# A change to a kernel

A Trainium2 kernel in raw Bass. Each change is traced through the code before it is run; then its result is given, and at the end why.

## The inputs

From the reference program:

~~~python
D_MODEL = 1024
BATCH = 1
SEQ = 128
DEPTH = 2
DEC_BATCH = 1
DEC_SEQ = 1024
PAST_LEN = 128
GRID_W = 64
N_EVEN = (DEPTH + 1) // 2
N_ODD = DEPTH // 2
ATT_WIDTH = D_MODEL // 2
POOL_WIDTH = D_MODEL - ATT_WIDTH
ATT_HEADS = 4
ATT_DH = ATT_WIDTH // (2 * ATT_HEADS)
ATT_DV = 2 * ATT_DH
Q_BLOCK = 128
ROPE_BASE = 10000.0
POOL_WINDOWS = (2, 4, 8, 16)
POOL_GROUP = POOL_WIDTH // len(POOL_WINDOWS)
GLA_HEADS = 4
GLA_DK_TOTAL = D_MODEL // 2
GLA_DV_TOTAL = D_MODEL
GLA_DK = GLA_DK_TOTAL // GLA_HEADS
GLA_DV = GLA_DV_TOTAL // GLA_HEADS
GATE_RANK = 16
GATE_TEMP = 16.0
CHUNK = 64
ODD_IN = 2 * GLA_DK_TOTAL + 2 * GLA_DV_TOTAL + 2 * GATE_RANK
FFN_HIDDEN = ((8 * D_MODEL + 3 * 256 - 1) // (3 * 256)) * 256
EPS = 1e-6
kernel_name = "hybrid_diffattn_pool_gla_prefix_dit_step"
F32 = jnp.float32
_drawn_inputs = setup_inputs
def setup_inputs(seed: int = 0) -> dict:
    key = jax.random.key(seed)
    ks = jax.random.split(key, 32)
    def nrm(k, shape, scale):
        return jax.random.normal(k, shape, F32) * scale
    D = D_MODEL
    return {
        "x_prompt": nrm(ks[0], (BATCH, SEQ, D), 1.0),
        "x_sample": nrm(ks[1], (DEC_BATCH, DEC_SEQ, D), 1.0),
        "c": nrm(ks[2], (DEC_BATCH, D), 1.0),
        "cache_attn_k": nrm(ks[3], (DEC_BATCH, N_EVEN, PAST_LEN, ATT_HEADS, 2, ATT_DH), 1.0),
        "cache_attn_v": nrm(ks[4], (DEC_BATCH, N_EVEN, PAST_LEN, ATT_HEADS, ATT_DV), 1.0),
        "state_gla": nrm(ks[5], (DEC_BATCH, N_ODD, 2, GLA_HEADS, GLA_DK, GLA_DV), 0.5),
        "c_ctx": nrm(ks[6], (D,), 1.0),
        "norm1_g": 1.0 + nrm(ks[7], (DEPTH, D), 0.05),
        "norm2_g": 1.0 + nrm(ks[8], (DEPTH, D), 0.05),
        "w_mod": nrm(ks[9], (DEPTH, D, 6 * D), 0.5 * D ** -0.5),
        "b_mod": nrm(ks[10], (DEPTH, 6 * D), 0.02),
        "w_in_even": nrm(ks[11], (N_EVEN, D, 3 * ATT_WIDTH + POOL_WIDTH), D ** -0.5),
        "lam_params": nrm(ks[12], (N_EVEN, 4, ATT_DH), 0.1),
        "subln_g": 1.0 + nrm(ks[13], (N_EVEN, ATT_WIDTH), 0.05),
        "w_pool": nrm(ks[14], (N_EVEN, len(POOL_WINDOWS), POOL_GROUP, POOL_GROUP), POOL_GROUP ** -0.5),
        "pool_scale": 1.0 + nrm(ks[15], (N_EVEN, POOL_WIDTH), 0.1),
        "w_out_even": nrm(ks[16], (N_EVEN, D, D), D ** -0.5),
        "w_in_odd": nrm(ks[17], (N_ODD, D, ODD_IN), D ** -0.5),
        "w_gate_up": nrm(ks[18], (N_ODD, 2, GATE_RANK, GLA_DK_TOTAL), GATE_RANK ** -0.5),
        "b_gate": nrm(ks[19], (N_ODD, 2, GLA_DK_TOTAL), 0.1),
        "gla_norm_g": 1.0 + nrm(ks[20], (N_ODD, GLA_DV_TOTAL), 0.05),
        "w_out_odd": nrm(ks[21], (N_ODD, GLA_DV_TOTAL, D), GLA_DV_TOTAL ** -0.5),
        "w_ffn_in": nrm(ks[22], (DEPTH, D, 2 * FFN_HIDDEN), D ** -0.5),
        "w_ffn_out": nrm(ks[23], (DEPTH, FFN_HIDDEN, D), FFN_HIDDEN ** -0.5),
        "final_g": 1.0 + nrm(ks[24], (D,), 0.05),
    }
def setup_inputs(seed=0):
    import zlib
    import numpy as np
    out = dict(_drawn_inputs(seed))
    spreads = {}
    factors = {'cache_attn_k': 5.096,
     'cache_attn_v': 4.338,
     'state_gla': 8.0,
     'lam_params': 3.79,
     'subln_g': 3.496,
     'pool_scale': 2.696,
     'gla_norm_g': 5.919,
     'norm2_g': 2.883}
    for name, (base, spread) in spreads.items():
        noise = np.random.default_rng([zlib.crc32(name.encode()), seed]).standard_normal(out[name].shape)
        drawn = base * np.exp(spread * noise) if base else spread * noise
        out[name] = jnp.asarray(drawn.astype(out[name].dtype))
    for name, factor in factors.items():
        out[name] = (out[name] * factor).astype(out[name].dtype)
    return out
~~~

## The kernel

This version passes the check below. Parts that the changes do not touch are left out, as marked.

~~~python
from contextlib import ExitStack
import concourse.bass as bass
from concourse import mybir
F32 = mybir.dt.float32
F32R = mybir.dt.float32r
U32 = mybir.dt.uint32
ALU = mybir.AluOpType
ACT = mybir.ActivationFunctionType
AX_X = mybir.AxisListType.X
P = 128
D = 1024
KT = D // P
# ... lines 13 to 15 left out
NC = 3
CW = T // NC
# ... lines 18 to 31 left out
PADW = PAD + CTX + 2 * PAD + LAT + PAD
# ... lines 33 to 43 left out
def build(nc, inp, out):
    base = (nc.sbuf_base + 63) // 64 * 64
    def at(name, shape, dtype, offset):
        return nc.alloc_sbuf_tensor_at(name, shape, dtype, offset=base + offset)
    XB = 4 * KT * T
    C0 = 6656
    HH0, HL0, X0, W0 = C0, C0 + XB, C0 + 2 * XB, C0 + 3 * XB
# ... lines 51 to 62 left out
    ones = const("ones", [P, P])
# ... lines 64 to 114 left out
    def scale_columns(dve, n):
        kind = (SCALE1, SCALE2)[n % 2]
        dve.scalar_tensor_tensor(out=amod[:, n], in0=mod[:, n // 2, kind * KT:(kind + 1) * KT, :], scalar=1.0,
                                 in1=gnorm[:, n].unsqueeze(2).broadcast_to([P, KT, 2]), op0=ALU.add, op1=ALU.mult)
    mod_flat = mod[:].rearrange("p l m v -> p (l m) v")
    bmod_flat = bmod[:].rearrange("p l m -> p (l m)")
    class ModulationBeside:
        def __init__(self, sem, k, ps, offset, small, m0, tiles, scales=(), junk=None):
            self.m0, self.tiles, self.scales = m0, tiles, scales
            self.wmt = [at(f"wmt{k}_{j}", [P, D], F32, offset + j * 4 * D) for j in range(2)]
            self.silu_row = at(f"silu_row{k}", [P, 2, D], F32, offset + 8 * D)
            self.acc = at(f"macc{k}", [P, 4, 2], F32, small)
            assert tiles % 4 == 0 and max(small + 32, offset + 16 * D) <= END
            self.row_in, self.row_silu = sem("row_in"), sem("row_silu")
            self.wmt_in, self.wmt_used = [sem(f"wmt_in{j}") for j in range(2)], sem("wmt_used")
            self.mod_taken = sem("mod_taken")
            if ps is None:
                self.unused = at(f"munused{k}", [P, D], F32, junk)[:]
            else:
                self.unused = ps[:, 6:8].rearrange("p b n -> p (b n)")
# ... lines 135 to 143 left out
        def multiply(self, dve, n):
# ... lines 145 to 154 left out
            if n % 4 == 3:
                group = slice(self.m0 + n - 3, self.m0 + n + 1)
                dve.wait_ge(self.wmt_used, 2 * n + 2)
                dve.tensor_tensor(mod_flat[:, group], self.acc[:], bmod_flat[:, group].unsqueeze(2).broadcast_to([P, 4, 2]),
                                  ALU.add).then_inc(self.mod_taken, 1)
        def finish(self, dve):
            if self.scales:
                dve.wait_ge(self.mod_taken, self.tiles // 4)
            for n in self.scales:
                scale_columns(dve, n)
    def product(pe, acc, w_hi, w_lo, in_hi, in_lo, first, last, resumed=False):
        pe.matmul(acc, w_hi, in_hi, start=first, stop=False, skip_group_check=resumed)
# ... lines 167 to 178 stand in the diff
            added = 0
            self.place, self.adds = {}, {}
            for e, (ft, c) in enumerate(order):
                if c in self.adds:
                    added += 1
                self.adds[c] = added
                self.place[ft, c] = (e, None if self.first(ft, c) else added - 1)
        def first(self, ft, c):
# ... lines 187 to 195 stand in the diff
            if a is None or (ft, c) in self.order[len(self.order) - self.direct:]:
                return
# ... lines 198 to 204 stand in the diff
            mm = pe.matmul(bank, ones[:], self.stat[:, c], start=True, stop=not direct)
# ... lines 206 to 212 stand in the diff
            self.power(act, c)
        def logarithm(self, act, c, bank):
            act.wait_ge(self.averaged, c + 1)
            act.activation(self.stat[:, c], bank, ACT.Ln, bias=eps[:], scale=1.0 / D).then_inc(self.logged, 1)
        def power(self, act, c):
            act.wait_ge(self.logged, c + 1)
            act.activation(self.stat[:, c], self.stat[:, c], ACT.Exp, scale=-0.5).then_inc(self.rooted, 1)
        def scale(self, dve, c, kk):
            if kk == 0:
                dve.wait_ge(self.rooted, c + 1)
            for cols, v in pieces[c]:
                loc = slice(cols.start - c * CW, cols.stop - c * CW)
                last = dve.scalar_tensor_tensor(out=hl_f32[:, kk, cols], in0=x[:, kk, cols], scalar=amod[:, self.n, kk, v:v + 1],
                                                in1=self.stat[:, c, loc], op0=ALU.mult, op1=ALU.mult)
            last.then_inc(self.scaled, 1)
        def high_part(self, act, c, kk):
            act.wait_ge(self.scaled, KT * c + kk + 1)
            for cols, v in pieces[c]:
                last = act.activation(hh[:, kk, cols], hl_f32[:, kk, cols], ACT.Identity,
                                      bias=mod[:, self.layer, self.shift * KT + kk, v:v + 1])
            last.then_inc(self.high, 1)
        def low_part(self, dve, c, kk):
            dve.wait_ge(self.high, KT * c + kk + 1)
            for cols, v in pieces[c]:
                last = dve.scalar_tensor_tensor(out=hl[:, kk, cols], in0=hl_f32[:, kk, cols],
                                                scalar=mod[:, self.layer, self.shift * KT + kk, v:v + 1],
                                                in1=hh[:, kk, cols].bitcast(F32), op0=ALU.add, op1=ALU.subtract)
            last.then_inc(self.low, 1)
        def scale_final(self, dve, c, kk):
            if kk == 0:
                dve.wait_ge(self.rooted, c + 1)
            dve.scalar_tensor_tensor(out=hl_f32[:, kk, cs[c]], in0=x[:, kk, cs[c]], scalar=gnorm[:, self.n, kk:kk + 1],
                                     in1=self.stat[:, c], op0=ALU.mult, op1=ALU.mult).then_inc(self.scaled, 1)
# ... lines 246 to 253 left out
    class FirstGlaHead:
        def __init__(self):
            TB = 4 * T
            self.q_t = at("first_q_t", [P, 2, T], F32, W0 + 16 * TB)
            self.qk = at("first_qk", [P, 2, T], F32, W0 + 18 * TB)
            self.k_t = at("first_k_t", [P, 2, T], F32, W0 + 2 * TB)
            self.decay = at("first_decay", [P, 2, NCHUNK], F32, W0 + 20 * TB + 16 * P)
# ... lines 261 to 265 left out
        def load(self, sp):
            for dst, j, done in ((self.q_t, 6, self.sums_in), (self.qk, 0, self.qk_in)):
                sp.dma_start(dst[:], gla_dram[j:j + 2].rearrange("m p t -> p m t")).then_inc(done, 16)
# ... lines 269 to 290 left out
    class OddProjection:
# ... lines 292 to 298 left out
        def __init__(self, sem, k, ps, w_dram, ffn):
            self.ps, self.w_dram, self.ffn, self.norm = ps, w_dram, ffn, None
            WB = 4 * D
            o = W0
            self.raw = [at(f"oraw{k}_{j}", [P, D], F32, o + j * WB) for j in range(2)]
            self.ex_raw = at(f"exraw{k}", [P, KT * DH], F32, o + 2 * WB)
            self.ex_hi = at(f"exhi{k}", [P, KT, DH], F32R, o + 2 * WB + 4 * KT * DH)
            self.ex_lo = at(f"exlo{k}", [P, KT, DH], F32R, o + 2 * WB + 8 * KT * DH)
            self.whi = at(f"owhi{k}", [P, self.NB, KT, P], F32R, W0 + 6 * WB)
            self.wlo = at(f"owlo{k}", [P, self.NB, KT, P], F32R, W0 + 10 * WB)
            o = W0 + 14 * WB
            self.turn = at(f"turn{k}", [P, 2, T], F32, o)
            self.turn_flat = self.turn[:].rearrange("p j t -> p (j t)")
            self.gd = at(f"gd{k}", [DH, T], F32, o + 8 * T)
            self.up = at(f"up{k}", [48, HEADS, P], F32, o + 12 * T)
            assert 12 * T + 4 * HEADS * P <= 4 * WB
            o = W0 + 18 * WB
            self.mods = ModulationBeside(lambda name: sem("odd_" + name), f"{k}_odd", None, o, o + 20 * D, 8 * KT, 24, (3,), junk=o + 16 * D)
            self.z = at(f"z{k}", [P, 2, T], F32, X0)
            self.soft = at(f"soft{k}", [P, 2, T], F32, X0 + 8 * T)
            self.decay_sum = at(f"decay_sum{k}", [P, 2, T], F32, X0 + 16 * T)
            self.scan_mask = at(f"scan_mask{k}", [P, T], F32, X0 + 24 * T)
            self.w_in = [sem(f"ow_in{j}") for j in range(2)]
            self.w_high, self.w_low, self.used_part = sem("ow_high"), sem("ow_low"), sem("used_part")
            self.copied, self.silu_out = sem("copied"), sem("silu_out")
            self.tile_out, self.sums_out = [sem(f"tile_out{j}") for j in range(2)], sem("sums_out")
            self.extra_in, self.extra_high_done, self.extra_low_done = sem("extra_in"), sem("extra_high"), sem("extra_low")
            self.extra_mm, self.extra_out = sem("extra_mm"), sem("extra_out")
            self.up_in, self.mask_in, self.spilled = sem("up_in"), sem("mask_in"), sem("spilled")
            self.z_done, self.z_out = sem("z_done"), sem("z_out")
            self.soft_step, self.gate_sum, self.scanned = sem("soft_step"), sem("gate_sum"), sem("scanned")
            self.head = first_gla_head
            self.head.begin(sem)
# ... lines 332 to 344 left out
        def sync(self, sp):
# ... lines 346 to 377 left out
            for c in range(NC):
                sp.wait_ge(self.ffn["added"], self.ffn["before_last"] + KT * (c + 1))
# ... lines 380 to 424 left out
        def scalar(self, act):
# ... lines 426 to 435 left out
            def softplus(h):
# ... lines 437 to 442 left out
                act.activation(self.soft[:], self.soft[:], ACT.Ln, bias=ones[:, 0:1]).then_inc(self.soft_step, 1)
# ... lines 444 to 480 left out
        def tensor(self, pe, mean_bank):
# ... lines 482 to 491 left out
            def first_pair():
                pe.wait_ge(self.extra_low_done, 1)
                pe.wait_ge(self.ffn["added"], self.ffn["before_last"] + NC * KT)
# ... lines 495 to 551 left out
        def vector(self, dve):
            def gate_sums(h):
# ... lines 554 to 560 left out
                dve.tensor_tensor_scan(self.decay_sum[:, 0], self.scan_mask[:], self.z[:, 0], 0.0, ALU.mult,
                                       ALU.add).then_inc(self.scanned, 1)
                dve.tensor_tensor_scan(self.decay_sum[:, 1, ::-1], self.scan_mask[:], self.z[:, 1, ::-1], 0.0, ALU.mult,
                                       ALU.add).then_inc(self.scanned, 1)
# ... lines 565 to 609 left out
    class OutWeights:
        place = (0, 1, 2, 1, 2, 0, 1, 2)
        tile_ahead = {3: 1, 4: 2, 5: 0, 6: 3, 7: 4}
        def __init__(self, name, w_dram, raw_off, first_off, over_raw_in=False):
            self.over_raw_in = over_raw_in
            def sem(what):
                semaphores.append(nc.alloc_semaphore(f"{name}_{what}"))
                return semaphores[-1]
            WB = 4 * D
            self.w_dram = w_dram
            self.raw = [at(f"{name}_raw{j}", [P, D], F32, raw_off + j * WB) for j in range(2)]
            off = [first_off, W0 + 18 * WB, W0 + 20 * WB]
            self.whi = [at(f"{name}_whi{j}", [P, KT, P], F32R, off[j]) for j in range(3)]
            self.wlo = [at(f"{name}_wlo{j}", [P, KT, P], F32R, off[j] + WB) for j in range(3)]
            self.w_in, self.w_high, self.w_low = [sem(f"w_in{j}") for j in range(2)], sem("w_high"), sem("w_low")
# ... lines 625 to 639 left out
    class LastHead:
# ... lines 641 to 644 left out
        def __init__(self, o_tok, esum, ss, rinv, oscale, half):
            self.o_tok, self.esum, self.ss, self.rinv, self.oscale, self.half = o_tok, esum, ss, rinv, oscale, half
            self.blocks = (range(0, 4), range(4, 8), range(8, 9))
# ... lines 648 to 651 left out
        def bank(self, b):
# ... lines 653 to 655 left out
        def scales(self, pool):
# ... lines 657 to 661 left out
            pool.tensor_scalar(self.oscale, self.oscale, 1.0 / P, EPS, ALU.mult, ALU.add).then_inc(self.scale_step, 1)
# ... lines 663 to 671 left out
        def turn(self, pe, b):
# ... lines 673 to 676 left out
            for j, t in enumerate(self.blocks[b]):
                mm = pe.transpose(self.bank(b)[:, j * P:(j + 1) * P], self.o_tok[:, t], ident[:])
            mm.then_inc(self.turned, 1)
        def high(self, act, b):
            act.wait_ge(self.turned, b + 1)
            act.activation(o_hi[HEADS - 1][:, self.cols(b)], self.bank(b), ACT.Copy,
                           scale=subg[:, HEADS - 1:HEADS]).then_inc(self.o_high, 1)
        def low(self, dve, b):
            dve.wait_ge(self.o_high, b + 1)
            dve.scalar_tensor_tensor(out=o_lo[HEADS - 1][:, self.cols(b)], in0=self.bank(b), scalar=subg[:, HEADS - 1:HEADS],
# ... lines 687 to 698 left out
    class LastGlaHead:
# ... lines 700 to 704 left out
        def __init__(self, o_tok, ss, rstd, half):
            self.o_tok, self.ss, self.rstd, self.half = o_tok, ss, rstd, half
            self.blocks = (range(0, 4), range(4, 8), range(8, 9))
# ... lines 708 to 714 left out
        def scales(self, pool):
            pool.tensor_scalar(self.rstd, self.ss, DK_SCALE * DK_SCALE / (2 * P), EPS, ALU.mult, ALU.add).then_inc(self.rooted, 1)
# ... lines 717 to 720 left out
        def turn(self, pe, b):
            j, blocks, cols, bank = self.part(b)
# ... lines 723 to 726 left out
            for i, t in enumerate(blocks):
                mm = pe.transpose(bank[:, i * P:(i + 1) * P], self.o_tok[:, t, j * P:(j + 1) * P], ident[:])
            mm.then_inc(self.turned, 1)
        def finish(self, dve, b):
            j, blocks, cols, bank = self.part(b)
            tile = self.first + j
            dve.wait_ge(self.turned, b + 1)
            dve.scalar_tensor_tensor(out=hl_f32[:, tile, cols], in0=bank, scalar=vnorm[:, tile:tile + 1],
                                     in1=hh_f32[:, tile, cols], op0=ALU.mult, op1=ALU.mult).then_inc(self.finished, 1)
        def high(self, act, b):
            j, blocks, cols, bank = self.part(b)
            act.wait_ge(self.finished, b + 1)
            act.activation(hh[:, self.first + j, cols], hl_f32[:, self.first + j, cols], ACT.Copy).then_inc(self.o_high, 1)
        def low(self, dve, b):
            j, blocks, cols, bank = self.part(b)
# ... lines 742 to 756 left out
    def trunk(layer, weights, residual, in_hi, in_lo, first_mod, MODS, scales=(), odd=None, result=None, pending=None):
        s, sem, ps, k = stage()
        N = FFN_PAIRS
        LAST = KT - 2
        with s:
            WB = 4 * D
            raw_in = at(f"raw_in{k}", [P, 2, 2 * D], F32, W0)
            wi_hi = at(f"wi_hi{k}", [P, 2, 2, KT, P], F32R, W0 + 6 * WB)
            wi_lo = at(f"wi_lo{k}", [P, 2, 2, KT, P], F32R, W0 + 10 * WB)
            wo_hi = at(f"wo_hi{k}", [P, 2, 2, KT // 2, P], F32R, W0 + 14 * WB)
            wo_lo = at(f"wo_lo{k}", [P, 2, 2, KT // 2, P], F32R, W0 + 16 * WB)
            wo_raw = at(f"wo_raw{k}", [P, 2, 2, KT // 2, P], F32, W0 + 16 * WB)
            s_hi = at(f"s_hi{k}", [P, 4, KT // 2, P], F32R, W0 + 2 * WB)
            s_lo = at(f"s_lo{k}", [P, 4, KT // 2, P], F32R, W0 + 4 * WB)
            s_raw = at(f"s_raw{k}", [P, 4, KT // 2, P], F32, W0 + 4 * WB)
            o = W0 + 18 * WB
            hid = at(f"hid{k}", [P, 2, NC, CW], F32, o)
            homes = ([o + 8 * T + 4 * CW * j for j in range(8)] + [W0 + 8 * WB + 4 * CW * j for j in range(5)]
                     + [W0 + 12 * WB + 4 * CW * j for j in range(5)])
# ... lines 776 to 780 left out
            order = [(m, c) for m in range(LAST) for c in range(NC)] + [(m, c) for c in range(NC) for m in (LAST, LAST + 1)]
            norm = Seam(sem, k, "mid", W0 + 4 * WB, order, 2 * layer + 1, layer, SHIFT2)
            mods = ModulationBeside(sem, k, None, W0 + 14 * WB, o + 4 * WB, first_mod, MODS, scales, junk=W0 + (10 if weights.over_raw_in else 2) * WB)
            MOD_AHEAD = pending.mods_ahead if pending is not None else 0
            place = {v: e for e, v in enumerate(order)}
# ... lines 786 to 789 left out
            if pending is not None:
                pending.begin(lambda name: sem("pending_" + name), ps)
            late = pending.late if pending is not None else ()
# ... lines 793 to 814 left out
            wsum, tsum = sem("wsum"), sem("tsum")
            made, silu_done, hid_done, fac_high, fac_low = sem("made"), sem("silu_done"), sem("hid_done"), sem("fac_high"), sem("fac_low")
            out_acc, added = sem("out_acc"), sem("added")
            f_in, f_out = inp["w_ffn_in"][layer], inp["w_ffn_out"][layer]
            L = N - 1
            BL = N_ITEMS * L
            closing = [(ft, c) for c in range(NC) for ft in range(KT)]
            end_bank = [ps[:, b, 0:CW] for b in (4, 0, 5)]
            x_final = lambda c, ft: BL + KT * c + ft + 1
            y_out = sem("y_out")
            if odd is not None:
                odd = OddProjection(sem, k, ps, odd, dict(win_low=win_low, made=made, out_acc=out_acc, added=added, before_last=BL))
# ... lines 827 to 833 stand in the diff
                def stream(g):
                    sp.dma_start(x[:, 2 * g:2 * g + 2], residual[:, 2 * g:2 * g + 2]).then_inc(x_in[g], 16)
                def load_in(i, t):
                    if weights.over_raw_in and isinstance(i, int):
                        if t == 0:
                            sp.wait_ge(weights.w_low, KT)
                        else:
                            sp.wait_ge(multiplied, NC * LAST)
                    sp.dma_start(raw_in[:, t], f_in[t]).then_inc(first_in[t], 16)
                def load_unit(i, t, ab):
                    wait(sp, win_low, i, 4, 2 * t + ab - 1)
# ... lines 845 to 855 left out
                if pending is None:
# ... lines 857 to 886 left out
                if odd is not None:
                    odd.sync(sp)
                    return
                for c in range(NC):
                    for g in range(KT // 2):
                        sp.wait_ge(tail.scaled, KT * c + 2 * g + 2)
# ... lines 893 to 895 left out
            def _(act):
# ... lines 897 to 923 left out
                def silu(i, n, t, c, bank):
                    wait(act, made, i, 12, bank[0] + 1)
                    if n == 0:
                        wait(act, fac_low, i, 9, 0)
                    act.activation(hid[:, t, c], ps[:, bank[0] % 4, 0:CW], ACT.Silu).then_inc(silu_done, 1)
# ... lines 929 to 947 left out
                def square_final(c, ft):
                    act.wait_ge(added, x_final(c, ft))
                    tail.square(act, ft, c)
# ... lines 951 to 969 left out
                if pending is None:
# ... lines 971 to 973 left out
                if pending is not None:
# ... lines 975 to 977 left out
                if pending is not None:
# ... lines 979 to 991 left out
                norm.root(act, 0, mean_bank[0])
# ... lines 993 to 998 left out
                norm.root(act, 1, mean_bank[1])
# ... lines 1000 to 1002 left out
                norm.root(act, 2, mean_bank[2])
# ... lines 1004 to 1028 left out
                if odd is not None:
                    odd.extra_high(act)
# ... lines 1031 to 1033 left out
                tail.root(act, 0, end_bank[0])
                silu(L, 5, 1, 2, (10,))
                if odd is not None:
                    for kk in range(4):
                        tail.high_part(act, 0, kk)
                    tail.high_part(act, 0, 4)
                    plain_high(5)
                    tail.high_part(act, 0, 5)
                    square_final(1, 0)
                    square_final(1, 1)
                    tail.high_part(act, 0, 6)
                    square_final(1, 2)
                    tail.high_part(act, 0, 7)
                    for ft in range(3, KT):
                        square_final(1, ft)
                    odd.cast(act, 0)
                    odd.cast(act, 1)
                    for ft in range(4):
                        square_final(2, ft)
                    tail.root(act, 1, end_bank[1])
                    for ft in range(4, KT):
                        square_final(2, ft)
                    for kk in range(KT):
                        tail.high_part(act, 1, kk)
                        if kk == 4:
                            tail.root(act, 2, end_bank[2])
                    for kk in range(KT):
                        tail.high_part(act, 2, kk)
                    odd.scalar(act)
                    return
# ... lines 1064 to 1075 stand in the diff
                def split_in(t):
                    pool.wait_ge(win_high, 2 * t + 2)
                    pool.tensor_tensor(wi_lo[:, t].rearrange("p a k n -> p (a k n)"), raw_in[:, t],
                                       wi_hi[:, t].rearrange("p a k n -> p (a k n)").bitcast(F32), ALU.subtract).then_inc(win_low, 2)
                def split_unit(i, t, ab):
                    wait(pool, win_high, i, 4, 2 * t + ab + 1)
                    pool.tensor_tensor(wi_lo[:, 0, ab].rearrange("p k n -> p (k n)"), raw_in[:, 0, ab * D:(ab + 1) * D],
                                       wi_hi[:, 0, ab].rearrange("p k n -> p (k n)").bitcast(F32), ALU.subtract).then_inc(win_low, 1)
                def split_out(i):
                    wait(pool, wout_high, i, 2, 1)
                    wait(pool, wsum, i, 4, 4)
                    pool.tensor_tensor(wo_lo[:].rearrange("p t h k n -> p (t h k n)"), wo_raw[:].rearrange("p t h k n -> p (t h k n)"),
# ... lines 1088 to 1101 left out
                if pending is not None:
# ... lines 1103 to 1129 left out
                if odd is not None:
                    odd.extra_low(pool)
                for c in range(2):
                    for ft in range(KT):
                        tail.total(pool, ft, c)
                if odd is not None:
                    odd.split(pool, 0)
                for ft in range(KT):
                    tail.total(pool, ft, 2)
                if odd is not None:
                    odd.split(pool, 1)
                if odd is not None:
                    odd.gpsimd(pool)
            @block.tensor
            def _(pe):
                def tile(m, c, kks=range(KT)):
# ... lines 1146 to 1148 left out
                    for kk in kks:
                        mm = product(pe, bank_at(m, c), weights.hi(m)[:, kk], weights.lo(m)[:, kk], in_hi(kk, cs[c]), in_lo(kk, cs[c]),
                                     kk == 0, kk == kks[-1] and kks is not early)
                    if kks is not early:
# ... lines 1153 to 1160 left out
                def item(i, e):
                    what, m, bank, ft, c = items[e]
                    acc = ps[:, bank, 0:CW]
# ... lines 1164 to 1166 left out
                    wait(pe, added, i, N_ITEMS, before_in_bank(e))
# ... lines 1168 to 1181 left out
                def hidden(i, n, beside=(), order=blocks):
                    t, ab, c = order[n]
# ... lines 1184 to 1191 left out
                    elif n == 11 and order is last_blocks:
# ... lines 1193 to 1205 left out
                def contract(c, fts=range(KT)):
                    pe.wait_ge(fac_low, 9 * L + (4, 5, 6)[c])
                    pe.wait_ge(wout_low, 2 * L + 1)
                    for ft in fts:
                        pe.wait_ge(added, BL + (max(0, KT * c + ft - 3)))
                        for t in range(2):
                            f = plain_fac[t, c]
                            mm = product(pe, ps[:, 4 + ft % 4, 0:CW], wo_hi[:, t, ft // 4, ft % 4], wo_lo[:, t, ft // 4, ft % 4],
                                         fac_hi[f][:], fac_lo[f][:], t == 0, t == 1)
                        mm.then_inc(out_acc, 1)
# ... lines 1216 to 1223 left out
                if pending is not None:
# ... lines 1225 to 1234 left out
                for m in range(2 if pending is not None else 0, LAST):
# ... lines 1236 to 1264 left out
                body(1)
                with pe.Fori(2, L) as i:
                    body(i)
                for n, beside in enumerate(portions(CLOSING)):
                    hidden(L, n, beside)
                for n in range(6, 9):
                    hidden(L, n, order=last_blocks)
                contract(0)
                hidden(L, 9, order=last_blocks)
                tail.mean(pe, 0, end_bank[0])
                for n in (10, 11):
# ... lines 1276 to 1285 stand in the diff
                    tail.mean(pe, 2, end_bank[2])
            @block.vector
            def _(dve):
                def evict(m, c):
                    dve.wait_ge(multiplied, place[m, c] + 1)
                    dve.wait_ge(x_in[m // 2], 16)
                    for cols, v in pieces[c]:
                        loc = slice(cols.start - c * CW, cols.stop - c * CW)
                        last = dve.scalar_tensor_tensor(out=x[:, m, cols], in0=bank_at(m, c)[:, loc],
                                                        scalar=mod[:, layer, GATE1 * KT + m, v:v + 1], in1=x[:, m, cols],
                                                        op0=ALU.mult, op1=ALU.add)
                    last.then_inc(taken, 1)
                def gate(i, n, t, c, block):
                    wait(dve, silu_done, i, 6, n + 1)
                    wait(dve, made, i, 12, block + 1)
                    dve.tensor_tensor(hid[:, t, c], ps[:, block % 4, 0:CW], hid[:, t, c], ALU.mult).then_inc(hid_done, 1)
                def add_into(ft, c, bank):
                    for cols, v in pieces[c]:
                        loc = slice(cols.start - c * CW, cols.stop - c * CW)
                        last = dve.scalar_tensor_tensor(
                            out=x[:, ft, cols], in0=ps[:, bank, loc],
                            scalar=mod[:, layer, GATE2 * KT + ft, v:v + 1], in1=x[:, ft, cols],
                            op0=ALU.mult, op1=ALU.add)
                    last.then_inc(added, 1)
                def add(i, e):
                    what, m, bank, ft, c = items[e]
                    wait(dve, out_acc, i, N_ITEMS, e + 1)
                    if before_in_x(e) is not None:
                        wait(dve, added, i, N_ITEMS, before_in_x(e))
                    add_into(ft, c, bank)
                def plain_add(c, fts=range(KT)):
                    for ft in fts:
                        dve.wait_ge(out_acc, BL + KT * c + ft + 1)
                        add_into(ft, c, 4 + ft % 4)
                def weight_sums(i):
# ... lines 1321 to 1323 left out
                    dve.tensor_tensor(s[0], a21, a22, ALU.add).then_inc(wsum, 1)
# ... lines 1325 to 1350 left out
                def late_factors(i):
                    hidden_sum(i, 4, hid[:, 1, 2], hid[:, 0, 2], ALU.subtract)
                    hidden_sum(i, 2, fac_raw[4][:], hid[:, 0, 1], ALU.add)
# ... lines 1354 to 1356 left out
                def portions(i, counts):
                    a = 0
                    for n, count in enumerate(counts):
                        for e in range(a, a + count):
                            add(i - 1, e)
# ... lines 1362 to 1374 left out
                if pending is not None:
# ... lines 1376 to 1412 left out
                plain_add(0)
                gate(L, 4, 1, 1, 9)
                plain_low(4)
                if odd is not None:
                    tail.through(dve, 0, 0, 4)
                    gate(L, 5, 1, 2, 11)
                    tail.through(dve, 0, 4, 7)
                    plain_low(5)
                    tail.through(dve, 0, 7, 8)
                    plain_add(1, range(0, 3))
                    tail.through(dve, 0, 8, 9)
                    plain_add(1, range(3, 6))
                    tail.through(dve, 0, 9, KT + 2)
                    plain_add(1, range(6, KT))
                    plain_add(2)
                    odd.vector(dve)
                    return
                for kk in range(4):
                    tail.scale_final(dve, 0, kk)
                gate(L, 5, 1, 2, 11)
                plain_low(5)
                plain_add(1, range(0, 4))
# ... lines 1435 to 1443 stand in the diff
        KALL = T + CTX
        UN = NT
        UNITS = HEADS * UN
        KB = NT
        with s:
            set0 = P0_OFF
            o = w_off
            cv = at(f"cv{k}", [P, HEADS, P], F32, o)
            wp = at(f"wp{k}", [P, HEADS, P], F32, o + 2048)
            o += 4096
            turned_q = at(f"turned_q{k}", [P, LAT], F32, o)
# ... lines 1455 to 1525 left out
            def _(sp):
                def turn_heads(src, dst, done):
                    for b in range(8):
                        to, of = slice(16 * b, 16 * b + 16), slice(16 * (b ^ 1), 16 * (b ^ 1) + 16)
                        sp.dma_start(dst[to, :], src[of, lat]).then_inc(done, 16)
# ... lines 1531 to 1533 left out
                for dst, src in ((cos, inp["c_cos"]), (sin, inp["c_sin"])):
                    sp.dma_start(dst[:], src).then_inc(trig_in, 16)
# ... lines 1536 to 1547 left out
            def _(dve):
# ... lines 1549 to 1559 left out
                def rope_sum(h, n):
                    src, t = (q_of, k_of)[n](h), (turned_q, turned_k)[n]
                    dve.wait_ge(rope_part, 4 * (h - 1) + 2 * n + 2)
                    dve.tensor_tensor(src[:, lat], src[:, lat], t[:], ALU.add).then_inc(roped, 1)
                def combine(n):
# ... lines 1565 to 1572 left out
                    dve.scalar_tensor_tensor(out=prob[0][r][:, 0:w], in0=prob[1][r][:, 0:w], scalar=w1[:, r:r + 1],
                                             in1=prob[0][r][:, 0:w], op0=ALU.mult, op1=ALU.add).then_inc(combined, 1)
# ... lines 1575 to 1611 left out
            def _(act):
# ... lines 1613 to 1642 left out
                def exps(n):
# ... lines 1644 to 1646 left out
                    for a in range(2):
                        act.wait_ge(maxed, 2 * n + a + 1)
                        dst, src = prob[a][r], ps[:, 3 * a:3 * a + 3, 0:CW]
                        if u == 0:
                            act.activation(dst[:, 0:CTX], ps[:, 3 * a, 0:CTX], ACT.Exp, bias=nmax[:, r, a:a + 1],
                                           accum_out=esum[:, h % 2, a, u:u + 1]).then_inc(exped, 1)
                        else:
                            act.activation(dst[:].rearrange("p (b n) -> p b n", b=NC), src, ACT.Exp, bias=nmax[:, r, a:a + 1],
# ... lines 1655 to 1710 left out
            def _(pool):
# ... lines 1712 to 1720 left out
                def scales(h):
# ... lines 1722 to 1728 left out
                    pool.tensor_scalar(oscale[:, r], oscale[:, r], 1.0 / P, EPS, ALU.mult, ALU.add).then_inc(final_step, 1)
# ... lines 1730 to 1846 left out
    def opening(w_dram, result, w_off):
        s, sem, ps, k = stage()
# ... lines 1849 to 1851 left out
        with s:
# ... lines 1853 to 1863 left out
            stat = at(f"stat{k}", [P, T], F32, o)
            even = at(f"even{k}", [P, T], F32, o + 4 * T)
            odd = [stat, at(f"odd{k}", [P, T], F32, o + 8 * T)]
# ... lines 1867 to 1880 left out
            squared, summed, averaged, logged, rooted = (sem("squared"), sem("summed"), sem("averaged"), sem("logged"),
# ... lines 1882 to 1900 left out
            def _(sp):
# ... lines 1902 to 1925 left out
                for p in range(PAIRS):
# ... lines 1927 to 1933 left out
                    if p == 2:
                        sp.wait_ge(rows_done, GROUPS)
                        for dst, src in ((cos, inp["c_cos"]), (sin, inp["c_sin"])):
                            sp.dma_start(dst[:], src).then_inc(trig_in, 16)
# ... lines 1938 to 1946 left out
            def _(act):
# ... lines 1948 to 1965 left out
                for g in range(GROUPS):
                    act.wait_ge(x_in[g], 16)
                    if g:
                        act.wait_ge(summed, g)
                    act.activation(even[:], x[:, 2 * g], ACT.Square).then_inc(squared, 1)
                act.wait_ge(cleared, 3)
                act.activation(silu_c[:, 0, 0:1], ones[:, 0:1], ACT.Ln)
                act.wait_ge(averaged, GROUPS)
                act.activation(stat[:].rearrange("p (b n) -> p b n", b=NC), ps[:, 0:NC, 0:CW], ACT.Ln, bias=eps[:],
                               scale=1.0 / D).then_inc(logged, 1)
                act.wait_ge(logged, 1)
                act.activation(stat[:], stat[:], ACT.Exp, scale=-0.5).then_inc(rooted, 1)
# ... lines 1978 to 1993 left out
            def _(pool):
                pool.memset(silu_pad[:], 0.0).then_inc(cleared, 1)
                pool.memset(ones[:], 1.0).then_inc(cleared, 1)
# ... lines 1997 to 2014 left out
                def double(g, b):
                    src, dst, n = win[0 if b == 0 else 1 + (b - 1) % 2], win[1 + b % 2], PADW + 1 - (2 << b)
                    then(pool.tensor_tensor(dst[:, 0:n], src[:, 0:n], src[:, 1 << b:n + (1 << b)], ALU.add))
# ... lines 2018 to 2041 left out
            def _(pe):
# ... lines 2043 to 2074 left out
                for g in range(GROUPS):
                    pe.wait_ge(summed, g + 1)
                    for c in range(NC):
                        mm = pe.matmul(ps[:, c, 0:CW], ones[:], odd[g % 2][:, cs[c]], start=g == 0, stop=g == GROUPS - 1)
# ... lines 2079 to 2102 left out
            def _(dve):
                def total(g):
# ... lines 2105 to 2107 left out
                    dve.tensor_tensor(odd[g % 2][:], x[:, 2 * g + 1], x[:, 2 * g + 1], ALU.mult).then_inc(own_squared, 1)
                    dve.wait_ge(squared, g + 1)
                    dve.wait_ge(own_squared, g + 1)
                    dve.tensor_tensor(odd[g % 2][:], odd[g % 2][:], even[:], ALU.add).then_inc(summed, 1)
                def modulation_of(g):
                    dve.wait_ge(mod_done, g + 1)
                    tiles = slice(2 * g, 2 * g + 2)
                    dve.tensor_tensor(kinds(mod[:, 0, 0:2 * KT])[:, :, tiles],
                                      ps[:, 7, 8 * g:8 * g + 8].rearrange("p (a m v) -> p a m v", a=2, v=2),
                                      bmod[:, 0, 0:2 * KT].rearrange("p (a m) -> p a m", a=2)[:, :, tiles].unsqueeze(3).broadcast_to([P, 2, 2, 2]),
                                      ALU.add).then_inc(modulated, 1)
                    dve.wait_ge(modulated, 2 * g + 1)
                    dve.scalar_tensor_tensor(out=amod[:, 0, tiles], in0=mod[:, 0, SCALE1 * KT + 2 * g:SCALE1 * KT + 2 * g + 2], scalar=1.0,
                                             in1=gnorm[:, 0, tiles].unsqueeze(2).broadcast_to([P, 2, 2]), op0=ALU.add,
# ... lines 2122 to 2135 left out
                def scale(kk):
                    for cols, v in ((slice(0, CTX), 0), (slice(CTX, T), 1)):
                        last = dve.scalar_tensor_tensor(out=hl_f32[:, kk, cols], in0=x[:, kk, cols], scalar=amod[:, 0, kk, v:v + 1],
                                                        in1=stat[:, cols], op0=ALU.mult, op1=ALU.mult)
                    last.then_inc(scaled, 1)
                def low_part(kk):
                    dve.wait_ge(high, kk + 1)
                    for cols, v in ((slice(0, CTX), 0), (slice(CTX, T), 1)):
                        last = dve.scalar_tensor_tensor(out=hl[:, kk, cols], in0=hl_f32[:, kk, cols],
                                                        scalar=mod[:, 0, SHIFT1 * KT + kk, v:v + 1], in1=hh[:, kk, cols].bitcast(F32),
                                                        op0=ALU.add, op1=ALU.subtract)
                    last.then_inc(low, 1)
                def rope(n):
# ... lines 2149 to 2161 left out
                    dve.tensor_tensor(src[:, lat], src[:, lat], turned[:], ALU.add).then_inc(roped, 1)
# ... lines 2163 to 2165 left out
                dve.tensor_reduce(sgn[:], rot_t[:], AX_X, ALU.add, negate=True)
                dve.tensor_reduce(pick[:], ident[:].rearrange("p (q n) -> p n q", n=32)[:, 0:2], AX_X, ALU.add).then_inc(picked, 1)
# ... lines 2168 to 2189 left out
                dve.tensor_reduce(lamw[:, 0:2], lamp[:, 0:3:2], AX_X, ALU.add).then_inc(lam_step, 1)
                dve.tensor_scalar(subg[:], subg[:], 1.0 - LAM_INIT, None, ALU.mult)
                for p in range(PAIRS):
# ... lines 2193 to 2196 left out
                    if p == 0:
# ... lines 2198 to 2200 left out
                        dve.tensor_scalar(neglam[:], lamw[:, 4:5], -LAM_INIT, None, ALU.add)
                mods.finish(dve)
    def gla(weights, first_head):
        s, sem, ps, k = stage()
        TB = 4 * T
        OC = 2 * P
        NPAIR = NCHUNK // 2
        KVS = 2 * NPAIR
        with s:
# ... lines 2210 to 2246 left out
            for n in range(KVS):
# ... lines 2248 to 2255 left out
                for src, m, dst in todo:
                    group.append((d, src, m, dst, latest[d]))
                    count += 1
                    latest[d] = count
                    made.setdefault((d, dst), count)
# ... lines 2261 to 2338 left out
            def _(act):
# ... lines 2340 to 2364 left out
                def out_of_psum(h, t):
                    n = NT * h + o_place[t]
                    src, dst = ps[:, 6 + n % 2, 0:OC], o_tok[h % 2][:, t]
# ... lines 2368 to 2371 left out
                    act.activation(dst, src, ACT.Square, accum_out=ss[h % 2][:, t:t + 1]).then_inc(squared, 1)
                    act.wait_ge(squared, n + 1)
                    act.activation(dst, src, ACT.Copy).then_inc(o_out, 1)
# ... lines 2375 to 2402 left out
            def _(pool):
# ... lines 2404 to 2413 left out
                def root(h):
                    n = 4 * h
                    pool.wait_ge(squared, NT * (h + 1))
                    need(pool, normed, NT * h)
                    pool.tensor_scalar(rstd[:], ss[h % 2][:], DK_SCALE * DK_SCALE / OC, EPS, ALU.mult, ALU.add).then_inc(rooted, 1)
                    pool.wait_ge(rooted, n + 1)
                    pool.tensor_tensor(rstd[:], rstd[:], half[:], ALU.pow).then_inc(rooted, 1)
                    pool.wait_ge(rooted, n + 2)
                    pool.tensor_scalar(rstd[:], rstd[:], DK_SCALE, None, ALU.mult).then_inc(rooted, 2)
# ... lines 2423 to 2429 left out
                for h in range(HEADS):
                    if h + 1 < HEADS:
                        keys(h + 1, 0)
                    if h >= 1:
                        root(h - 1)
# ... lines 2435 to 2443 left out
            def _(dve):
# ... lines 2445 to 2448 left out
                def scores_out(h, r):
# ... lines 2450 to 2452 left out
                    dst = a_t[h % 2][:, blocks.start:blocks.stop]
                    dve.wait_ge(a_done, ROUNDS * h + r + 1)
                    if d == 0:
                        if r == 0:
                            need(dve, o_done, NT * (h - 1))
                        dve.tensor_tensor(dst, src, twice.broadcast_to([P, w, P]), ALU.mult).then_inc(a_out, 1)
                    else:
                        dve.wait_ge(a_out, ROUNDS * h + r - len(BLOCKS) + 1)
                        dve.copy_predicated(dst, strict.bitcast(U32).broadcast_to([P, w, P]), src).then_inc(a_out, 1)
                def step(h, n):
                    dve.wait_ge(kv_done, KVS * h + n + 1)
                    for d, src, chunk, dst, before in updates[n]:
                        kv = ps[:, KV_BANKS[n % 2][chunk % 2], 0:OC]
                        if dst == d:
                            need(dve, states_out, 32 * h)
                        elif h >= 1:
                            dve.wait_ge(o_done, NT * (h - 1) + o_place[dst // 2] + 1)
                        if src is None:
                            dve.tensor_scalar(state[d][:, dst], kv, 1.0, None, ALU.mult).then_inc(stepped, 1)
                        else:
# ... lines 2473 to 2476 left out
                            dve.scalar_tensor_tensor(out=state[d][:, dst], in0=state[d][:, src],
                                                     scalar=decay[h % 2][:, d, chunk:chunk + 1], in1=kv,
                                                     op0=ALU.mult, op1=ALU.add).then_inc(stepped, 1)
# ... lines 2480 to 2490 left out
                dve.tensor_tensor(mask_gla[:, 0], mask_gla[:, 0], a_t[1][:, 0], ALU.add).then_inc(masked, 1)
# ... lines 2492 to 2508 left out
            def _(pe):
# ... lines 2510 to 2540 left out
                def outputs(h, t):
# ... lines 2542 to 2549 left out
                    bank = 6 + n % 2
                    pe.matmul(ps[:, bank, 0:OC], a_t[h % 2][:, t], v_tok[h % 2][:, t], start=True, stop=False, skip_group_check=True)
                    for d, c in inter[t]:
                        rows = slice(c % 2 * GCH, (c % 2 + 1) * GCH)
                        mm = pe.matmul(ps[rows, bank, 0:OC], q_t[h % 2][:, d, c * GCH:(c + 1) * GCH], state[d][:, c],
# ... lines 2555 to 2588 left out
    even_out = OutWeights("even_out", inp["w_out_even"], W0 + 40 * D, W0 + 48 * D)
    first_gla_head = FirstGlaHead()
    last_head = attention(qkvu, WQ, even_out)
    trunk(0, even_out, inp["x"], lambda kk, cols: (o_hi[kk] if kk < HEADS else p_hi[kk - HEADS])[:, cols],
          lambda kk, cols: (o_lo[kk] if kk < HEADS else p_lo[kk - HEADS])[:, cols], MOD_FIRST + 36, 12, (2,), odd=inp["w_in_odd"], pending=last_head)
    recycle()
    odd_out = OutWeights("odd_out", inp["w_out_odd"], W0, W0 + 8 * D, over_raw_in=True)
# ... lines 2596 to 2599 left out
def layout(a):
# ... lines 2601 to 2605 left out
        kk, n = w.shape
# ... lines 2607 to 2624 left out
    order = []
    for h in range(HEADS):
        order += [h, 4 + h, 8 + 2 * h, 9 + 2 * h, 16 + 2 * h, 17 + 2 * h]
    r["w_in_odd"] = tiles(w[:, :ODD_TILES * P])[order]
# ... lines 2629 to 2662 left out
    e = np.ones((P, len(WINDOWS), 2, PAD), np.float32)
# ... lines 2664 to 2668 left out
    scan = np.ones((P, T), np.float32)
# ... lines 2670 to 2691 left out
~~~

## The check

Each version is built for the chip and then run in the instruction-level simulator with its race detector on. The run must end, and the outputs must be finite and agree with the reference within bounds. A version can fail by a data race, a semaphore race, a deadlock, NaN or inf, wrong values, a read of memory that it has not written, or a refusal by the build. The simulator fills memory that was never written with NaN and refuses most reads of bytes that still belong to an earlier tile. The race detector takes semaphore waits and drains, with what follows from them, as order. Queue order serves between TensorE's matmuls and transposes, except in the row-tile case below; on another engine it does not order a compute instruction's write after an earlier compute instruction's read, whatever the distance. It also counts as data races, when nothing orders them, two engines on one PSUM bank and 32-partition quadrant, reads included; two matmuls from different row tiles of one tiling mode into one bank and quadrant; and two Pool instructions in which different Q7 cores both read or both write the same 16 partitions, the cores being counted from each operand's start partition. A wait on an engine's compute instruction covers its earlier compute instructions. Most reads of SBUF or PSUM bytes last written under another tensor's name are refused, padding included.

## Change 1, to the kernel above

~~~diff
--- before.py
+++ after.py
@@ -167,12 +167,12 @@
         pe.matmul(acc, w_hi, in_lo, start=False, stop=False, skip_group_check=resumed)
         return pe.matmul(acc, w_lo, in_hi, start=False, stop=last, skip_group_check=resumed)
     class Seam:
-        def __init__(self, sem, k, tag, offset, order, n, layer=None, shift=None, direct=0):
-            self.order, self.n, self.layer, self.shift, self.direct = order, n, layer, shift, direct
+        def __init__(self, sem, k, tag, offset, order, n, layer=None, shift=None, direct=0, ring=2):
+            self.order, self.n, self.layer, self.shift, self.direct, self.ring = order, n, layer, shift, direct, ring
             k = f"{k}_{tag}"
             sem = lambda name, sem=sem: sem(f"{tag}_{name}")
             self.stat = at(f"stat{k}", [P, NC, CW], F32, offset)
-            self.sq = [at(f"sq{k}_{j}", [P, CW], F32, offset + 4 * CW * (NC + j)) for j in range(2)]
+            self.sq = [at(f"sq{k}_{j}", [P, CW], F32, offset + 4 * CW * (NC + j)) for j in range(ring)]
             self.squared, self.summed, self.averaged = sem("squared"), sem("summed"), sem("averaged")
             self.logged, self.rooted = sem("logged"), sem("rooted")
             self.scaled, self.high, self.low = sem("scaled"), sem("high"), sem("low")
@@ -187,9 +187,9 @@
             return next(f for f, b in self.order if b == c) == ft
         def square(self, act, ft, c):
             e, a = self.place[ft, c]
-            if a is not None and a >= 2:
-                act.wait_ge(self.summed, a - 1)
-            dst = self.stat[:, c] if a is None else self.sq[a % 2][:]
+            if a is not None and a >= self.ring:
+                act.wait_ge(self.summed, a - self.ring + 1)
+            dst = self.stat[:, c] if a is None else self.sq[a % self.ring][:]
             act.activation(dst, x[:, ft, cs[c]], ACT.Square).then_inc(self.squared, 1)
         def total(self, pool, ft, c):
             e, a = self.place[ft, c]
@@ -198,7 +198,7 @@
             pool.wait_ge(self.squared, e + 1)
             if a:
                 pool.wait_ge(self.summed, a)
-            pool.tensor_tensor(self.stat[:, c], self.stat[:, c], self.sq[a % 2][:], ALU.add).then_inc(self.summed, 1)
+            pool.tensor_tensor(self.stat[:, c], self.stat[:, c], self.sq[a % self.ring][:], ALU.add).then_inc(self.summed, 1)
         def mean(self, pe, c, bank):
             direct = [v for v in self.order[len(self.order) - self.direct:] if v[1] == c]
             pe.wait_ge(self.summed, self.adds[c] - len(direct))
@@ -206,7 +206,7 @@
             for v in direct:
                 e, a = self.place[v]
                 pe.wait_ge(self.squared, e + 1)
-                mm = pe.matmul(bank, ones[:], self.sq[a % 2][:], start=False, stop=v == direct[-1])
+                mm = pe.matmul(bank, ones[:], self.sq[a % self.ring][:], start=False, stop=v == direct[-1])
             mm.then_inc(self.averaged, 1)
         def root(self, act, c, bank):
             self.logarithm(act, c, bank)
@@ -827,7 +827,7 @@
                 tail = Seam(sem, k, "end", W0 + 4 * WB, closing, 2, 1, SHIFT1)
                 odd.norm = tail
             else:
-                tail = Seam(sem, k, "end", W0 + 4 * WB, closing, 4, direct=2)
+                tail = Seam(sem, k, "end", W0 + 4 * WB, closing, 4, direct=4, ring=4)
             block = s.enter_context(nc.Block())
             @block.sync
             def _(sp):
@@ -1064,12 +1064,11 @@
                 plain_high(5)
                 for ft in range(KT):
                     square_final(1, ft)
-                for ft in range(6):
+                for ft in range(3):
                     square_final(2, ft)
-                tail.logarithm(act, 1, end_bank[1])
-                for ft in range(6, KT):
+                tail.root(act, 1, end_bank[1])
+                for ft in range(3, KT):
                     square_final(2, ft)
-                tail.power(act, 1)
                 tail.root(act, 2, end_bank[2])
             @block.gpsimd
             def _(pool):
@@ -1276,10 +1275,11 @@
                     hidden(L, n, order=last_blocks)
                 pe.wait_ge(tail.logged, 1)
                 contract(1)
-                contract(2, range(0, 6))
+                first_fts = 6 if odd is not None else 3
+                contract(2, range(0, first_fts))
                 pe.wait_ge(silu_done, 6 * N)
                 tail.mean(pe, 1, end_bank[1])
-                contract(2, range(6, KT))
+                contract(2, range(first_fts, KT))
                 if odd is not None:
                     odd.tensor(pe, end_bank[2])
                 else:
@@ -1435,9 +1435,11 @@
                 for kk in range(4, KT):
                     tail.scale_final(dve, 0, kk)
                     plain_add(1, range(kk, kk + 1))
-                plain_add(2)
+                plain_add(2, range(0, 7))
+                tail.scale_final(dve, 1, 0)
+                plain_add(2, range(7, KT))
                 for c in (1, 2):
-                    for kk in range(KT):
+                    for kk in range(1 if c == 1 else 0, KT):
                         tail.scale_final(dve, c, kk)
     def attention(qkvu, w_off, weights):
         s, sem, ps, k = stage()
~~~

### Trace

1. The hunks in order.
   - Hunk 1 gives `Seam` a `ring` (default 2) and allocates `ring` buffers `sq`.
   - Hunk 2 makes `square` wait on `summed` by ring distance and index `sq[a % ring]`.
   - Hunk 3 has `total` read `sq[a % ring]`.
   - Hunk 4 has the direct matmuls of `mean` read `sq[a % ring]`.
   - Hunk 5 sets `direct=4, ring=4` on the last `tail`, formerly `direct=2`.
   - Hunk 6, ScalarE: three squares of column block 2, then the whole `root` of block 1, then five squares.
   - Hunk 7, TensorE: without `odd`, `contract(2)` is split at 3, with `mean(1)` between the parts.
   - Hunk 8, VectorE: `scale_final(1, 0)` moves between `plain_add` of fts 0 to 6 and ft 7.

2. Space for the longer ring. T = 128 + 1024 = 1152, so CW = 384 and one `sq` takes 1536 bytes. `stat` takes 4608 bytes from W0 + 16384. So `sq[0]` is at W0+20992, `sq[1]` at 22528, `sq[2]` at 24064 and `sq[3]` at 25600, ending at 27136. `wi_hi` begins at W0 + 6*4096 = 24576. The last 1024 bytes of `sq[2]` and all of `sq[3]` therefore lie on `wi_hi[:, 0, 0]` (24576 to 28672). Does a matmul still need those weights? The first square into `sq[2]` is c=0, ft=3 (a=2), after `act.wait_ge(added, x_final(c, ft))`. That add waits for `out_acc` from `contract(0)`, which TensorE issues after `hidden(L, 8)`. Only hidden 9, 10 and 11 come later. Their consumers `gate(L, 4, 1, 1, 9)` and `gate(L, 5, 1, 2, 11)` name t=1, whose weights start at 24576 + 8192. The lines of `last_blocks` are left out, but the gate calls fit t=1. The Pool reads of `wi_hi` precede the `win_low` counts needed by the weights' use. Each `sq` is written whole under its own name before it is read. No fault is shown here.

3. Ring counts. `closing` runs c outside and ft inside. For c=0, ft 1 to 7 get a = 0 to 6 and `adds[0]` = 7. For c=1, a = 7 to 13 and `adds[1]` = 14. For c=2, a = 14 to 20 and `adds[2]` = 21. A square with a=4 waits for `summed` >= 1, which is add 0, the reader of `sq[0]`. A middle trip, a=10, waits for 7, add 6, also slot 2. The last, a=20, waits for 17, add 16, slot 0. With ring=2 the expression gives a-1 as before. Reuse is ordered.

4. Direct squares. `self.order[len(self.order) - self.direct:]` is now c=2, ft 4 to 7, with a = 17, 18, 19, 20 and slots 1, 2, 3, 0, all distinct. Their square waits are 14, 15, 16 and 17. Pool adds a=14, 15, 16 for ft 1 to 3 and stops at `summed` = 17. All waits can be met. `mean(2)` waits for 21 - 4 = 17, which can be met too. The sum is complete: `stat` holds ft 0 to 3 and four matmuls add ft 4 to 7.

5. Deadlock around `mean(1)`. ScalarE squares (2,0) to (2,2), then waits for `averaged` >= 2. Those squares need adds through BL+19. TensorE issues `contract(2, range(0, 3))`, whose last wait is `added` >= BL + 15, and VectorE can then add ft 0 to 2. `mean(1)` needs `summed` >= 14, from the c=1 squares issued earlier. After it, ft 3 waits for BL+16 and ft 7 for BL+20. VectorE does fts 0 to 6 before `scale_final(1, 0)`, which waits for `rooted` >= 2; that needs only `mean(1)` and ScalarE. No cycle.

6. The moved `scale_final(1, 0)`. It writes `hl_f32[:, 0, cs[1]]`. Hidden matmuls 9 to 11, the last possible readers of `hl`, precede the `contract(2)` matmuls on TensorE, and VectorE has waited for `out_acc` of ft 6. The final loop takes kk 1 to 7 for c=1 and 0 to 7 for c=2, so `scaled` still climbs in the order the output DMAs count. Closed.

7. Bank of `mean(1)`: `end_bank[1]` is bank 0. Its `summed` >= 14 stands on squared (1,7), so on the add BL+16, which VectorE issues after both last gates. `silu_done` covers the ScalarE reader. Closed.

8. Bank of `mean(2)`: `end_bank = [ps[:, b, 0:CW] for b in (4, 0, 5)]`, so bank 5. The contract results use `ps[:, 4 + ft % 4, 0:CW]`: for c=2, ft 4 is in bank 4, ft 5 in bank 5, ft 6 in bank 6, ft 7 in bank 7. Has VectorE finished reading ft 5 from bank 5 when `mm = pe.matmul(bank, ones[:], self.stat[:, c], start=True, stop=not direct)` writes it?

9. Waits held by TensorE at that matmul. In `contract`, ft 7 waited for BL + 16 + 7 - 3 = BL+20, which is the add of (2,3). In `mean`, the wait is `summed` >= 17. Add 16 waited for `squared` >= 20, the square of (2,3), which waited for `added` >= BL+20, again (2,3). The add of (2,5) is BL+22. No wait reaches it. The `squared` waits for the direct tiles stand after the first matmul, inside `for v in direct:`. The ft 5 square is e=21, `squared` >= 22, checked too late.

10. The earlier value for comparison: with `direct=2` the wait was 19, meaning add a=18, which is ft 5, whose square stood on `added` >= BL+22, the exact reader of bank 5. The larger `direct` removes that edge. The lines after `contract(2, range(first_fts, KT))` go straight to `tail.mean(pe, 2, end_bank[2])`, so nothing else supplies it.

11. Consequence. The VectorE `add_into(5, 2, 5)` reads bank 5 with no order against a TensorE write of all 128 partitions of the same bank. The Trainium skill's PSUM page says TensorE and VectorE on one bank and quadrant together raise a collision that the hardware does not arbitrate. If the matmul came first, the ft 5 product would also be overwritten before being added. The missing order does not depend on the schedule.

12. Weighing. The ring arithmetic, overlay, root order and scaled counts hold as far as the printed lines show. The one fault is the lost order between VectorE's read of c=2, ft=5 in bank 5 and the opening matmul of `mean(2)`. The run should end by the race detector reporting a PSUM data race there, ahead of any value comparison.

Verdict before the run: it fails with a data race (chance of passing: 4 in 100).

### Result

The version read memory that it had not written, or went out of bounds.

~~~text
RuntimeError: Attempt to read data for sbuf tensor wi_hi5_14549 (id: 221) accessed memory that's potentially conflicting with
  - sq5_end_2_14596 (line 47, 
~~~

## Trying a fix

The message, cut after `line 47` (the shared return in `at`), says a read of `wi_hi5` met bytes now owned by `sq5_end_2`. With `ring=4` that buffer spans W0+24064 to W0+25600, across the start of `wi_hi` at W0+24576. Step 2 dismissed the overlap by taking t=1 to be in the upper half. `split_unit` uses slot 0 whatever t is, and factor homes reuse the upper half. Hidden 10, likely the reader, follows `contract(0)`, whose adds permit the square. All four buffers need dead storage. Starting the tail at W0+12288 ends it at W0+23040, on `s_hi` and `s_lo`, whose products precede `contract(0)`. The race of steps 8 to 11 is real too: `mean(2)` needs `x_final(2, 5)`.

~~~diff
--- before.py
+++ after.py
@@ -828,5 +828,5 @@
                 odd.norm = tail
             else:
-                tail = Seam(sem, k, "end", W0 + 4 * WB, closing, 4, direct=4, ring=4)
+                tail = Seam(sem, k, "end", W0 + 3 * WB, closing, 4, direct=4, ring=4)
             block = s.enter_context(nc.Block())
             @block.sync
@@ -1284,4 +1284,5 @@
                     odd.tensor(pe, end_bank[2])
                 else:
+                    pe.wait_ge(added, x_final(2, 5))
                     tail.mean(pe, 2, end_bank[2])
             @block.vector
~~~

The tail needs 4608 + 4*1536 = 10752 bytes and now stops 1536 bytes short of `wi_hi`. Its first square follows `contract(0)` and thus every product using `s_hi`. The added wait is for BL+22; VectorE reaches that add before `scale_final(1, 0)`, so no cycle arises, and bank 5 is read before `mean(2)` writes it. The remaining risk is a left-out late use of the upper half of `s_hi`; the loop's structure makes that unlikely. Chance of passing: 86 in 100.

The patched version passed the check.

The run confirms that the whole version passes, with no chip run. The patch cures the overlap and gives up nothing of the change. Moving the tail and the wait for `x_final(2, 5)` ran together, so neither is proven alone, and the bank 5 race never showed in a run. "Its first square follows `contract(0)`" is too strong: `act.wait_ge(added, x_final(c, ft))` asks only for BL+1, the first result, which already follows the `s_hi` products in TensorE's queue as far as the printed lines show; the body of `item` is partly left out.

## Why change 1 failed

The rule is that scratch may take over bytes of a weight buffer only after the last read of the weights in those bytes. `tail.mean(pe, 0, end_bank[0])` waits for `summed` >= 7, so the column block 0 squares a=2 and a=6 are written before `for n in (10, 11):` runs. With two buffers, `sq` ended 512 bytes below `wi_hi`.

On a chip the matmul would take squares as weights and give wrong numbers, since the bytes are physically shared; this follows from the code's addresses and was not run.

The trace in hindsight. Step 2 computed the overlap correctly, then let the t index select the slot. The printed `split_unit`, and the place of `tail.mean(pe, 0, end_bank[0])` before `for n in (10, 11):`, were enough to doubt it. The half `ab` that hidden 10 reads is chosen in left-out lines; the message shows only that some pending matmul reads half 0 of slot 0, since `sq[2]` meets `wi_hi` only in half 0 of slot 0. Step 6's claims about `hl` do not touch this.

The order that steps 8 to 11 found missing is missing by the code. No run shows that race, because the check stopped earlier; the patched version supplies the order with `pe.wait_ge(added, x_final(2, 5))`, a wait for BL+22. Step 12 was false where it said that the overlay holds and called the bank 5 order "the one fault", and its expected race report did not come, since the check refused a read first; all of this follows from step 2's slip.

To carry over. When a scratch ring grows over a weight buffer, find which slot the last pending matmuls read from the lines that fill or split that slot, not from the tile index, and compare their place in the queue with the first write to the new scratch.
